# A change to a kernel

A Trainium2 kernel in Tile for eight cores. Each change is traced through the code before it is run; then its result is given, and at the end why.

## The inputs

From the reference program:

~~~python
D_MODEL = 1024
BATCH = 1
SEQ = 512
DEPTH = 2
N_A_LAYERS = DEPTH // 2
N_B_LAYERS = DEPTH - N_A_LAYERS
D_SSM = D_MODEL
SSM_GROUP = 16
N_GROUPS = D_SSM // SSM_GROUP
STATE = 64
N_HEADS = 16
HEAD_DIM = 64
D_ATT = N_HEADS * HEAD_DIM
D_FF = 2816
CONV_W = 3
Q_BLOCK = 128
EPS = 1e-6
DT_MIN = 1e-3
DT_MAX = 1e-1
kernel_name = "yoco_s5_stickbreaking_convffn"
_drawn_inputs = setup_float32
def setup_float32(seed: int = 0) -> dict:
    key = jax.random.key(0)
    ks = jax.random.split(key, 24)
    f32 = jnp.float32
    nrm = lambda k, shape, s: jax.random.normal(k, shape, f32) * s
    n_idx = jnp.arange(STATE, dtype=f32)
    return {
        "x": jax.random.normal(ks[0], (BATCH, SEQ, D_MODEL), f32),
        "norm_mix": 1.0 + nrm(ks[1], (DEPTH, D_MODEL), 0.02),
        "norm_ffn": 1.0 + nrm(ks[2], (DEPTH, D_MODEL), 0.02),
        "norm_kv": 1.0 + nrm(ks[3], (D_MODEL,), 0.02),
        "norm_final": 1.0 + nrm(ks[4], (D_MODEL,), 0.02),
        "ssm_w_in": nrm(ks[5], (N_A_LAYERS, D_MODEL, D_SSM), D_MODEL ** -0.5),
        "ssm_a_re": -0.5 * jnp.exp(nrm(ks[6], (N_A_LAYERS, N_GROUPS, STATE), 0.05)),
        "ssm_a_im": math.pi * n_idx + nrm(ks[7], (N_A_LAYERS, N_GROUPS, STATE), 0.01),
        "ssm_log_dt": jax.random.uniform(ks[8], (N_A_LAYERS, N_GROUPS), f32,
                                         minval=math.log(DT_MIN), maxval=math.log(DT_MAX)),
        "ssm_b_re": nrm(ks[9], (N_A_LAYERS, N_GROUPS, STATE, SSM_GROUP), (2 * SSM_GROUP) ** -0.5),
        "ssm_b_im": nrm(ks[10], (N_A_LAYERS, N_GROUPS, STATE, SSM_GROUP), (2 * SSM_GROUP) ** -0.5),
        "ssm_c_re": nrm(ks[11], (N_A_LAYERS, N_GROUPS, SSM_GROUP, STATE), (2 * STATE) ** -0.5),
        "ssm_c_im": nrm(ks[12], (N_A_LAYERS, N_GROUPS, SSM_GROUP, STATE), (2 * STATE) ** -0.5),
        "ssm_d": nrm(ks[13], (N_A_LAYERS, N_GROUPS, SSM_GROUP), 1.0),
        "ssm_w_glu": nrm(ks[14], (N_A_LAYERS, D_SSM, 2 * D_MODEL), D_SSM ** -0.5),
        "kv_w": nrm(ks[15], (D_MODEL, 2 * D_ATT), D_MODEL ** -0.5),
        "attn_w_q": nrm(ks[16], (N_B_LAYERS, D_MODEL, D_ATT), D_MODEL ** -0.5),
        "attn_w_o": nrm(ks[17], (N_B_LAYERS, D_ATT, D_MODEL), D_ATT ** -0.5),
        "ffn_w_up": nrm(ks[18], (DEPTH, D_MODEL, 2 * D_FF), D_MODEL ** -0.5),
        "ffn_conv_w": nrm(ks[19], (DEPTH, CONV_W, 1, D_FF), CONV_W ** -0.5),
        "ffn_conv_b": nrm(ks[20], (DEPTH, D_FF), 0.01),
        "ffn_w_down": nrm(ks[21], (DEPTH, D_FF, D_MODEL), D_FF ** -0.5),
    }
def setup_float32(seed=0):
    import zlib
    import numpy as np
    out = dict(_drawn_inputs(seed))
    spreads = {}
    factors = {'norm_mix': 5.397,
     'norm_ffn': 2.792,
     'norm_kv': 5.365,
     'norm_final': 2.871,
     'ssm_a_re': 8.0,
     'ssm_b_re': 3.203,
     'ssm_b_im': 3.168,
     'ssm_c_re': 3.215,
     'ssm_c_im': 3.161,
     'ffn_conv_b': 8.0}
    for name, (base, spread) in spreads.items():
        noise = np.random.default_rng([zlib.crc32(name.encode()), seed]).standard_normal(out[name].shape)
        drawn = base * np.exp(spread * noise) if base else spread * noise
        out[name] = __import__('jax').numpy.asarray(drawn.astype(out[name].dtype))
    for name, factor in factors.items():
        out[name] = (out[name] * factor).astype(out[name].dtype)
    return out
def setup_inputs():
    return {k: jnp.asarray(v).astype(jnp.bfloat16) for k, v in setup_float32(0).items()}
~~~

## The kernel

This version passes the check below.

~~~python
import math
from contextlib import ExitStack
import numpy as np
import concourse.bass as bass
from concourse import mybir
G8 = [list(range(8))]
ACT = mybir.ActivationFunctionType
ALU = mybir.AluOpType
BF = mybir.dt.bfloat16
F32 = mybir.dt.float32
HF = mybir.dt.float16
AX8 = ("core_a", "core_b", "hbm")
TWO_PI = 6.2831845
MAGIC = 12582912.0
def input_shard_spec():
    return {
        "ssm_w_in": (None, None, AX8),
        "ssm_a_re": (None, AX8, None),
        "ssm_a_im": (None, AX8, None),
        "ssm_log_dt": (None, AX8),
        "ssm_b_re": (None, AX8, None, None),
        "ssm_b_im": (None, AX8, None, None),
        "ssm_c_re": (None, AX8, None, None),
        "ssm_c_im": (None, AX8, None, None),
        "ssm_d": (None, AX8, None),
        "attn_w_q": (None, None, AX8),
        "ffn_conv_w": (None, None, None, AX8),
        "ffn_conv_b": (None, AX8),
        "ffn_w_down": (None, AX8, None),
    }
def _consts():
    p = np.arange(128)
    ident = np.eye(128)
    bmask = (p[:, None] // 16 == p[None, :] // 16).astype(np.float32)
    tri = -(p[:, None] >= p[None, :]).astype(np.float32)
    ones = -np.ones((128, 128), np.float32)
    cm = (p[:, None] < p[None, :]).astype(np.float32)
    bm = np.where(cm > 0, 0.0, -60000.0)
    perm = np.zeros((128, 128))
    perm[p[:64] + 64, p[:64]] = 1
    perm[p[:64], p[:64] + 64] = -1
    b16 = np.concatenate([ident, bmask, perm, tri, ones, cm, bm], 1)
    b16 = b16.astype(np.float16)
    sel32 = (p[:, None] % 32 == p[None, :] % 32).astype(np.float32)
    kv = np.tile(np.arange(9)[None, :], (128, 1))
    cv = np.tile((8 * np.arange(64))[None, :], (128, 1))
    sgn = np.where(p < 64, 1.0, -1.0)[:, None]
    even = ((p // 16) % 2 == 0).astype(np.float32)[:, None]
    hpi = np.full((128, 1), math.pi / 2)
    mhalf = np.full((128, 1), -0.5)
    f32 = np.concatenate([kv, cv, sgn, -sgn, even, 1 - even, hpi, mhalf, sel32], 1)
    return b16, f32.astype(np.float32)
def kernel(tc, ins, outs):
    nc = tc.nc
    out = outs[0]
    b16_np, f32_np = _consts()
    b16_d = nc.inline_tensor(b16_np, name="cst_b16")
    f32_d = nc.inline_tensor(f32_np, name="cst_f32")
    NF = f32_np.shape[1]
    pid = nc.sync.partition_id()
    with tc.sbuf_pool(name="sb", bufs=1) as sb:
        def T(shape, dt, name, tag=None, bufs=1):
            if tag is None:
                return sb.tile(shape, dt, name=name)
            return sb.tile(shape, dt, name=name, tag=tag, bufs=bufs)
        ET = mybir.EngineType
        cur = [None, None]
        stack = ExitStack()
        def scratch(name, engines=()):
            stack.close()
            if name:
                cur[0] = stack.enter_context(tc.sbuf_pool(name=name, bufs=1, reuse_waits="tile"))
                cur[1] = stack.enter_context(tc.psum_pool(name="p" + name, bufs=1, reuse_waits="tile"))
                stack.enter_context(tc.manual_schedule(engines=set(engines)))
        scratch("sc1", (ET.Pool, ET.SP, ET.PE, ET.DVE, ET.Activation))
        def S(shape, dt, name, tag=None, bufs=1):
            if tag is None:
                return cur[0].tile(shape, dt, name=name)
            return cur[0].tile(shape, dt, name=name, tag=tag, bufs=bufs)
        def PS(tag, shape=(128, 512), dt=F32, bufs=None):
            return cur[1].tile(list(shape), dt, name=tag, tag=tag, bufs=bufs or {"mm": 6, "acc": 2, "tr": 2, "b4": 1}[tag])
        V, A, P, TE, SY = nc.vector, nc.scalar, nc.gpsimd, nc.tensor, nc.sync
        cf = T([128, NF], F32, "cf")
        cb = T([128, 896], HF, "cb")
        x0 = T([64, 1024], BF, "x0")
        ldt = T([128, 8], BF, "ldt")
        rowsA, rowsN, rowsB = T([16, 128], BF, "rowsA"), T([16, 128], BF, "rowsN"), T([8, 128], BF, "rowsB")
        bst = T([128, 2, 8, 16], BF, "bst")
        cnat = T([128, 192], BF, "cnat")
        win = T([128, 8, 128], BF, "win")
        dcol = T([128, 1], BF, "dcol")
        crow = T([8, 352], BF, "crow")
        wglu = T([128, 8, 2048], BF, "wglu")
        xr = [T([128, 256], BF, f"xr{h}") for h in range(2)]
        wup = [T([128, 8, 2, 352], BF, f"wup{l}") for l in range(2)]
        wdn = [T([128, 3, 1024], BF, f"wdn{l}") for l in range(2)]
        wq = T([128, 8, 128], BF, "wq")
        wkv = T([128, 8, 2, 128], BF, "wkv")
        wo = T([128, 8, 1024], BF, "wo")
        gfin = T([128, 256], BF, "gfin")
        gnf = [T([128, 256], BF, f"gnf{l}") for l in range(2)]
        warm = T([128, 1], F32, "warm")
        V.memset(warm[:], 0.0)
        CA = [S([128, 9, 4, 48], HF, f"CA{i}") for i in range(2)]
        mm_ = [S([128, 8, 64], HF, f"m{i}") for i in range(2)]
        rho = S([128, 8, 64], F32, "rho")
        V.memset(rho[:, :, 0:1], 0.0)
        for i in range(2):
            V.memset(CA[i][:, :, :, 16:32], 0.0)
            V.memset(mm_[i][:, :, 0:1], 0.0)
        A.dma_start(out=rowsA[0:8, :], in_=ins["ssm_a_re"][0].unsqueeze(1).to_broadcast([8, 2, 64]))
        A.dma_start(out=rowsA[8:16, :], in_=ins["ssm_a_im"][0].unsqueeze(1).to_broadcast([8, 2, 64]))
        A.activation(warm[:], warm[:], ACT.Exp)
        P.dma_start(out=cb[:, 0:384], in_=b16_d[:, 0:384])
        P.dma_start(out=ldt[:], in_=ins["ssm_log_dt"][:, :].to_broadcast([128, 8]))
        for h in range(2):
            SY.dma_start(out=x0[32 * h:32 * h + 32, :], in_=ins["x"][0, bass.ds(pid * 32 + 256 * h, 32), :])
        P.dma_start(out=cf[:, 0:79], in_=f32_d[:, 0:79])
        P.dma_start(out=rowsN[:], in_=ins["norm_mix"].rearrange("l (k c) -> (l k) c", c=128))
        bre = ins["ssm_b_re"][0].rearrange("g p h -> p g h")
        bim = ins["ssm_b_im"][0].rearrange("g p h -> p g h")
        P.dma_start(out=cnat[:, 0:64], in_=ins["ssm_c_re"][0].rearrange("g h p -> (g h) p"))
        P.dma_start(out=cnat[:, 64:128], in_=ins["ssm_c_im"][0].rearrange("g h p -> (g h) p"))
        bld = [(bst[0:64, 0], bre), (bst[64:128, 0], bim), (bst[0:64, 1], bim), (bst[64:128, 1], bre)]
        wsrc = ins["ssm_w_in"][0].rearrange("(k p) c -> p k c", p=128)
        for k in range(0, 8, 4):
            SY.dma_start(out=win[:, k:k + 4, :], in_=wsrc[:, k:k + 4, :])
            SY.dma_start(out=bld[k // 2][0], in_=bld[k // 2][1])
            SY.dma_start(out=bld[k // 2 + 1][0], in_=bld[k // 2 + 1][1])
        def load_glu(k, c, n):
            return SY.dma_start(out=wglu[:, k, c:c + n], in_=ins["ssm_w_glu"][0, 128 * k:128 * k + 128, c:c + n])
        for i in range(3):
            load_glu(i // 2, 1024 * (i % 2), 1024)
        def after(d, gate):
            tc.add_manual_dep(d.ins, gate, mybir.DependencyInfo(mybir.DependencyClass.Sync, mybir.DependencyReason.DATA), reason="keeps the queue free for an exchange")
        def load_rest(gate):
            d = SY.dma_start(out=rowsB[0:8, :], in_=ins["norm_kv"].rearrange("(k c) -> k c", c=128))
            after(d, gate)
            SY.dma_start(out=crow[0:6, :], in_=ins["ffn_conv_w"].rearrange("l t o c -> (l t o) c"))
            SY.dma_start(out=crow[6:8, :], in_=ins["ffn_conv_b"][:, :])
            SY.dma_start(out=dcol[:], in_=ins["ssm_d"][0].rearrange("g h -> (g h)").unsqueeze(1))
            load_glu(1, 1024, 1024)
            for k in range(2, 8):
                load_glu(k, 0, 1024)
                load_glu(k, 1024, 1024)
            for h in range(2):
                for j in range(4):
                    SY.dma_start(out=xr[h][32 * j:32 * j + 32, :],
                                 in_=ins["x"][0, bass.ds(pid * 32 + 256 * h, 32), 256 * j:256 * j + 256])
            def load_row(dst, src, eng=SY):
                for j in range(4):
                    eng.dma_start(out=dst[32 * j:32 * j + 32, :], in_=src[256 * j:256 * j + 256].unsqueeze(0).to_broadcast([32, 256]))
            def load_up(l, v, gate=None):
                src = ins["ffn_w_up"][l].rearrange("(k p) c -> p k c", p=128)
                for k, n in ((0, 2), (2, 1), (3, 2), (5, 1), (6, 2)):
                    d = SY.dma_start(out=wup[l][:, k:k + n, v, :], in_=src[:, k:k + n, bass.ds(pid * 352 + 2816 * v, 352)])
                    if gate is not None:
                        after(d, gate)
                        gate = None
            def load_down(l, gate=None):
                for i in range(3):
                    n = 128 if i < 2 else 96
                    for c in range(0, 1024, 512):
                        d = SY.dma_start(out=wdn[l][0:n, i, c:c + 512], in_=ins["ffn_w_down"][l, 128 * i:128 * i + n, c:c + 512])
                        if gate is not None:
                            after(d, gate)
                            gate = None
            load_up(0, 0)
            load_up(0, 1)
            load_down(0)
            kvs = ins["kv_w"].rearrange("(k p) c -> p k c", p=128)
            qsrc = ins["attn_w_q"][0].rearrange("(k p) c -> p k c", p=128)
            for k in range(0, 8, 2):
                SY.dma_start(out=wq[:, k:k + 2, :], in_=qsrc[:, k:k + 2, :])
                SY.dma_start(out=wkv[:, k:k + 2, 0, :], in_=kvs[:, k:k + 2, bass.ds(pid * 128, 128)])
                SY.dma_start(out=wkv[:, k:k + 2, 1, :], in_=kvs[:, k:k + 2, bass.ds(pid * 128 + 1024, 128)])
            SY.dma_start(out=cb[:, 384:896], in_=b16_d[:, 384:896])
            for k in range(8):
                for c in range(0, 1024, 512):
                    SY.dma_start(out=wo[:, k, c:c + 512], in_=ins["attn_w_o"][0, 128 * k:128 * k + 128, c:c + 512])
            return load_row, load_up, load_down
        ident, bmask, perm, tri, mones, cmask, bneg = (cb[:, 128 * i:128 * i + 128] for i in range(7))
        kvec, cvec, sel32 = cf[:, 0:9], cf[:, 9:73], cf[:, 79:207]
        sgn, nsgn, mev, mod_, hpi, mhalf = (cf[:, 73 + i:74 + i] for i in range(6))
        def allgather(src, name, n, tag=None, dt=HF, stream=None):
            dst = S([128, 8, n], dt, name, tag, 3)
            with tc.collective(replica_groups=G8, shared_outs=[dst[:]], sems=1, stream=stream) as cc:
                inc = cc.remote_dma_broadcast_einops(dst[:], src, remote_sem=cc.sems[0], repeat="R p f -> S p R f")
                cc.wait_inc(cc.sems[0], inc, acquire=[dst[:]])
            return dst
        def alltoall(src, shape, pattern, name, sizes=None, tag=None, stream=None):
            dst = S(shape, HF, name, tag, 2)
            with tc.collective(replica_groups=G8, shared_outs=[dst[:]], sems=1, stream=stream) as cc:
                inc = cc.remote_dma_broadcast_einops(dst[:], src, remote_sem=cc.sems[0], rearrange=pattern, sizes=sizes)
                cc.wait_inc(cc.sems[0], inc, acquire=[dst[:]])
            return dst
        R, RN = T([128, 16], F32, "R"), T([128, 16], F32, "RN")
        pt = PS("tr")
        TE.matmul(pt[:, 0:16], rowsA[:, :], ident[0:16, 0:16], start=True, stop=True)
        V.tensor_copy(R[:], pt[:, 0:16])
        are, aim = R[:, 0:8], R[:, 8:16]
        g_nm0, g_nm1 = RN[:, 0:8], RN[:, 8:16]
        R2 = T([128, 8], F32, "R2")
        g_kv = R2[:, 0:8]
        cwt = T([128, 3, 8], F32, "cwt")
        def late_rows():
            pt = PS("tr")
            TE.matmul(pt[:, 0:8], rowsB[:, :], ident[0:8, 0:8], start=True, stop=True)
            V.tensor_copy(R2[:], pt[:, 0:8])
            pt = PS("tr")
            for i in range(3):
                n = 128 if i < 2 else 96
                TE.matmul(pt[0:n, 8 * i:8 * i + 8], crow[:, 128 * i:128 * i + n], ident[0:8, 0:8], start=True, stop=True, skip_group_check=True)
            V.tensor_copy(cwt[:, 0:2, :], pt[:, 0:16].rearrange("p (a b) -> p a b", a=2))
            V.tensor_copy(cwt[0:96, 2, :], pt[0:96, 16:24])
        def heat(n, tag="tr"):
            wt = PS(tag)
            for _ in range(n):
                TE.matmul(wt[:, 0:384], ident, cb[:, 0:384], start=True, stop=True)
        sq, f_, am, p1, p2 = (S([128, 2, 8], F32, n) for n in ("sq", "f", "am", "p1", "p2"))
        den = S([128, 8], F32, "den")
        araim = R[:, 0:16].rearrange("p (v g) -> p v g", v=2)
        V.tensor_tensor(sq[:], araim, araim, ALU.mult)
        V.tensor_tensor(den[:], sq[:, 0], sq[:, 1], ALU.add)
        V.reciprocal(den[:], den[:])
        heat(4)
        dt_ = S([128, 8], F32, "dt_")
        A.activation(dt_[:], ldt[:], ACT.Exp)
        ar, th = S([128, 8], F32, "ar"), S([128, 8], F32, "th")
        V.scalar_tensor_tensor(th[:], aim, 1.0 / (2 * math.pi), dt_[:], op0=ALU.mult, op1=ALU.mult)
        V.tensor_tensor(ar[:], are, dt_[:], ALU.mult)
        shk, shc = [128, 9, 8], [128, 8, 64]
        angk, rdk, mag = (S(shk, F32, n) for n in ("angk", "rdk", "mag"))
        angc, rdc = S(shc, F32, "angc"), S(shc, F32, "rdc")
        kb = kvec.unsqueeze(2).to_broadcast(shk)
        ss0, jk0 = S([64, 4], F32, "ss0"), S([64, 1024], F32, "jk0")
        A.activation(jk0[:, 0:512], x0[:, 0:512], ACT.Square, accum_out=ss0[:, 0:1])
        V.tensor_tensor_reduce(jk0[:, 512:1024], x0[:, 512:1024], x0[:, 512:1024], 1.0, 1024e-6, ALU.mult, ALU.add, ss0[:, 1:2])
        V.tensor_scalar(ss0[:, 2:3], ss0[:, 0:1], ss0[:, 1:2], 1.0 / 1024, op0=ALU.add, op1=ALU.mult)
        P.tensor_tensor(ss0[:, 3:4], ss0[:, 2:3], mhalf[0:64], ALU.pow)
        rs0 = ss0[:, 3:4]
        V.tensor_tensor(mag[:], ar[:].unsqueeze(1).to_broadcast(shk), kb, ALU.mult)
        A.activation(mag[:], mag[:], ACT.Exp)
        V.tensor_tensor(angk[:], th[:].unsqueeze(1).to_broadcast(shk), kb, ALU.mult)
        V.tensor_scalar(rdk[:], angk[:], MAGIC, MAGIC, op0=ALU.add, op1=ALU.subtract)
        V.tensor_tensor(angk[:], angk[:], rdk[:], ALU.subtract)
        prn = PS("acc")
        TE.matmul(prn[:, 0:16], rowsN[:, :], ident[0:16, 0:16], start=True, stop=True)
        V.tensor_copy(RN[:], prn[:, 0:16])
        heat(3)
        def cos_sin(ang, shape, name):
            cs = S([shape[0], 2] + shape[1:], F32, "cs" + name)
            ab = S(shape, F32, "ab" + name)
            A.activation(cs[:, 1], ang[:], ACT.Sin, scale=TWO_PI)
            A.activation(ab[:], ang[:], ACT.Abs)
            A.activation(cs[:, 0], ab[:], ACT.Sin, scale=-TWO_PI, bias=hpi)
            return cs
        csk = cos_sin(angk, shk, "k")
        h0 = T([64, 1024], HF, "h0")
        V.tensor_scalar(h0[:], x0[:], rs0, None, op0=ALU.mult)
        pt = PS("tr", (128, 1024), HF)
        for b in range(8):
            TE.transpose(pt[:, 64 * b:64 * b + 64], h0[:, 128 * b:128 * b + 128], ident[0:64, 0:64])
        V.tensor_tensor(angc[:], th[:].unsqueeze(2).to_broadcast(shc), cvec.unsqueeze(1).to_broadcast(shc), ALU.mult)
        V.tensor_copy(cnat[:, 128:192], cnat[:, 0:64])
        ptc = PS("tr")
        for v in range(2):
            TE.matmul(ptc[:, 128 * v:128 * v + 128], cnat[:, 64 * v:64 * v + 128], ident, start=True, stop=True, skip_group_check=True)
        h0T = [T([128, 8, 32], HF, f"h0T{h}") for h in range(2)]
        h0g = [S([128, 8, 256], HF, f"h0g{h}") for h in range(2)]
        for h in range(2):
            gate = V.tensor_tensor(h0T[h][:], pt[:, 0:512].rearrange("p (b h t) -> p h b t", b=8, h=2)[:, h],
                                   g_nm0.unsqueeze(2).to_broadcast([128, 8, 32]), ALU.mult)
        with tc.collective(replica_groups=G8, shared_outs=[h0g[0][:], h0g[1][:]], sems=2) as cc:
            incs = [cc.remote_dma_broadcast_einops(h0g[h][:], h0T[h][:].rearrange("p k t -> p (k t)"), remote_sem=cc.sems[h],
                                                   repeat="R p f -> S p R f") for h in range(2)]
            for h in range(2):
                cc.wait_inc(cc.sems[h], incs[h], acquire=[h0g[h][:]])
        load_row, load_up, load_down = load_rest(gate.ins.name)
        V.tensor_scalar(rdc[:], angc[:], MAGIC, MAGIC, op0=ALU.add, op1=ALU.subtract)
        ARI, ARh, ARx = S([128, 2, 9, 8], F32, "ARI"), S([128, 2, 9, 8], HF, "ARh"), S([128, 2, 8, 8, 16], HF, "ARx")
        V.tensor_tensor(ARI[:], csk[:], mag[:].unsqueeze(1).to_broadcast([128, 2, 9, 8]), ALU.mult)
        V.tensor_copy(ARh[:], ARI[:])
        XYc = S([128, 2, 8, 16], HF, "XYc")
        A.copy(ARx[:, 0], ARI[:, 0, 0:8, :].unsqueeze(3).to_broadcast([128, 8, 8, 16]))
        A.activation(XYc[:, 0].rearrange("p g h -> p (g h)"), ptc[:, 0:128], ACT.Copy, scale=sgn)
        A.mul(XYc[:, 1].rearrange("p g h -> p (g h)"), ptc[:, 128:256], -1.0)
        A.copy(ARx[:, 1], ARI[:, 1, 0:8, :].unsqueeze(3).to_broadcast([128, 8, 8, 16]))
        P.tensor_tensor(angc[:], angc[:], rdc[:], ALU.subtract)
        V.tensor_scalar(bst[:, 1], bst[:, 1], nsgn, None, op0=ALU.mult)
        V.tensor_scalar(am[:, 0], ARI[:, 0, 1, :], 1.0, None, op0=ALU.subtract)
        V.tensor_copy(am[:, 1], ARI[:, 1, 1, :])
        V.tensor_tensor(p1[:], am[:], are.unsqueeze(1).to_broadcast([128, 2, 8]), ALU.mult)
        V.tensor_tensor(p2[:], am[:], aim.unsqueeze(1).to_broadcast([128, 2, 8]), ALU.mult)
        V.tensor_tensor(f_[:, 0], p1[:, 0], p2[:, 1], ALU.add)
        V.tensor_tensor(f_[:, 1], p1[:, 1], p2[:, 0], ALU.subtract)
        V.tensor_tensor(f_[:], f_[:], den[:].unsqueeze(1).to_broadcast([128, 2, 8]), ALU.mult)
        m1, m2 = (S([128, 2, 8, 16], F32, f"bm{i}") for i in range(2))
        XY = S([128, 2, 8, 16], HF, "XY")
        for mt, v in ((m1, 0), (m2, 1)):
            V.tensor_tensor(mt[:], bst[:], f_[:, v, :].unsqueeze(1).unsqueeze(3).to_broadcast([128, 2, 8, 16]), ALU.mult)
        V.tensor_tensor(XY[:, 0], m1[:, 0], m2[:, 1], ALU.add)
        V.tensor_tensor(XY[:, 1], m1[:, 1], m2[:, 0], ALU.subtract)
        def ks(a, k):
            return a.unsqueeze(1).to_broadcast([128, k, 8, 16])
        def kg(v, k):
            return ARh[:, v, 0:k, :].unsqueeze(3).to_broadcast([128, k, 8, 16])
        c1, c2 = S([128, 9, 8, 16], HF, "c1"), S([128, 9, 8, 16], HF, "c2")
        P.tensor_tensor(c1[:], ks(XYc[:, 0], 9), kg(0, 9), ALU.mult)
        P.tensor_tensor(c2[:], ks(XYc[:, 1], 9), kg(1, 9), ALU.mult)
        P.tensor_copy(rho[:, :, 1:64], mag[:, 8, :].unsqueeze(2).to_broadcast([128, 8, 63]))
        csc = cos_sin(angc, shc, "c")
        cosT, sinT = csc[:, 0], csc[:, 1]
        q1, q2, AB = (S([128, 8, 8, 16], HF, n) for n in ("q1", "q2", "AB"))
        V.tensor_tensor(q1[:], ks(XY[:, 0], 8), ARx[:, 0], ALU.mult)
        V.tensor_tensor(q2[:], ks(XY[:, 1], 8), ARx[:, 1], ALU.mult)
        V.tensor_tensor(AB[:], q1[:], q2[:], ALU.add)
        heat(6)
        us, use = S([128, 8, 64], HF, "us"), S([128, 8, 2, 64], HF, "use")
        upp = [None, None]
        def umm(h):
            upp[h] = PS("acc")
            h0v = h0g[h][:].rearrange("p r (k t) -> p k r t", k=8)
            for k in range(8):
                TE.matmul(upp[h][:, 0:256].rearrange("p (r t) -> p r t", r=8), win[:, k, :], h0v[:, k], start=(k == 0), stop=(k == 7), skip_group_check=True)
        def uview(h):
            return upp[h][:, 0:256].rearrange("p (c r) -> p r c", r=8)
        W = S([128, 8, 192], HF, "W")
        umm(0)
        umm(1)
        A.activation(use[:, :, 0, 0:32], uview(0), ACT.Copy, scale=mev)
        V.tensor_scalar(use[:, :, 1, 0:32], uview(0), mod_, None, op0=ALU.mult)
        ptw = [PS("tr", (128, 4, 128), HF) for _ in range(2)]
        for k in range(8):
            TE.transpose(ptw[k // 4][:, k % 4, :], AB[:, k].rearrange("p g h -> p (g h)"), ident)
        A.activation(use[:, :, 0, 32:64], uview(1), ACT.Copy, scale=mev)
        V.tensor_scalar(use[:, :, 1, 32:64], uview(1), mod_, None, op0=ALU.mult)
        A.copy(W[:, 0:4, 0:128], ptw[0][:])
        V.tensor_copy(W[:, 4:8, 0:128], ptw[1][:])
        V.tensor_scalar(W[:, :, 128:192], W[:, :, 0:64], -1.0, None, op0=ALU.mult)
        pB = PS("b4", (128, 4, 512))
        for v in range(2):
            for r in range(8):
                for gp in range(4):
                    o = pB[:, gp, 0:256].rearrange("p (v e c) -> p v e c", v=2, e=2)[:, v]
                    TE.matmul(o, W[32 * gp:32 * gp + 32, 7 - r, 64 * v:64 * v + 128], use[32 * gp:32 * gp + 32, r],
                              start=(r == 0), stop=(r == 7), skip_group_check=True)
        for h in range(2):
            A.copy(us[:, :, 32 * h:32 * h + 32], uview(h))
        for e in range(2):
            V.tensor_tensor(CA[0][:, :, :, 32 * e:32 * e + 16],
                            c1[:].rearrange("p k (a e) h -> p k a e h", e=2)[:, :, :, e, :],
                            c2[:].rearrange("p k (a e) h -> p k a e h", e=2)[:, :, :, e, :], ALU.add)
        Kr, Kj = S([128, 8, 128], HF, "Kr"), S([128, 9, 128], HF, "Kj")
        dcf = S([128, 1], F32, "dcf")
        V.tensor_copy(dcf[:], dcol[:])
        V.tensor_scalar(Kj[:, 8, :], ident, dcf[:], None, op0=ALU.mult)
        for half in range(2):
            pk = PS("tr", (128, 4, 4, 2, 16))
            for e in range(2):
                TE.matmul(pk[:, :, :, e, :], XY[:, 0].rearrange("p g h -> p (g h)"), CA[0][:, 4 * half:4 * half + 4, :, 32 * e:32 * e + 16],
                          start=(e == 0), stop=True, skip_group_check=True)
            A.copy(Kr[:, half * 4:half * 4 + 4, :], pk[:].rearrange("p j a e h -> p j (a e h)"))
            P.tensor_tensor(Kj[:, 4 * half:4 * half + 4, :], Kr[:, 4 * half:4 * half + 4, :], bmask.unsqueeze(1).to_broadcast([128, 4, 128]), ALU.mult)
        P.dma_start(out=cf[:, 79:207], in_=f32_d[:, 79:207])
        load_row(gnf[0], ins["norm_ffn"][0], P)
        for kk in range(0, 9, 3):
            px = PS("tr", (128, 3, 4, 2, 16))
            for e in range(2):
                TE.matmul(px[:, :, :, e, :], perm, CA[0][:, kk:kk + 3, :, 32 * e:32 * e + 16], start=(e == 0), stop=True, skip_group_check=True)
            o = CA[1][:, kk:kk + 3, :, :]
            for e in range(2):
                A.copy(o[:, :, :, 32 * e:32 * e + 16], px[:, :, :, e, :])
        gl = T([128, 1], F32, "gl")
        A.activation(gl[:], warm[:], ACT.Gelu_apprx_tanh)
        Bt, Bu, St = (S([128, 8, 64], F32, n) for n in ("Bt", "Bu", "St"))
        pv = pB[:, :, 0:256].rearrange("p g (v e c) -> p v g e c", e=2, v=2)
        for t, v, tb in ((Bt, 0, cosT), (Bu, 1, sinT)):
            V.tensor_tensor(t[:].rearrange("p (g e) c -> p g e c", e=2), pv[:, v], tb.rearrange("p (g e) c -> p g e c", e=2), ALU.mult)
        V.tensor_tensor(Bt[:], Bt[:], Bu[:], ALU.add)
        V.tensor_tensor_scan(St[:].rearrange("p g c -> p (g c)"), rho[:].rearrange("p g c -> p (g c)"),
                             Bt[:].rearrange("p g c -> p (g c)"), 0.0, ALU.mult, ALU.add)
        for i, tb in enumerate((cosT, sinT)):
            V.tensor_tensor(mm_[i][:, :, 1:64], tb[:, :, 0:63], St[:, :, 0:63], ALU.mult)
        heat(2)
        yp = PS("acc")
        ypv = yp[:].rearrange("p (r c) -> p r c", r=8)
        TE.matmul(ypv[:], Kj[:, 8, :], us[:], start=True, stop=False, skip_group_check=True)
        for j in range(8):
            TE.matmul(ypv[:, j:8, :], Kj[:, j, :], us[:, 0:8 - j, :], start=False, stop=False, skip_group_check=True)
        for i in range(2):
            for r in range(8):
                for e in range(2):
                    for gp in range(4):
                        TE.matmul(ypv[32 * gp:32 * gp + 32, r, :], CA[i][:, r + 1, gp, 16 * e:16 * e + 32],
                                  mm_[i][:, 2 * gp + e, :], start=False, stop=(i == 1 and e == 1), skip_group_check=True)
        ysb = T([128, 8, 2, 4, 8], HF, "ysb")
        for h in range(2):
            A.activation(ysb[:, :, h], yp[:].rearrange("p (r h s c) -> p h s c r", r=8, h=2, s=8)[:, h], ACT.Gelu_apprx_tanh)
        yg = T([128, 8, 64], HF, "yg")
        with tc.collective(replica_groups=G8, shared_outs=[yg[:]], sems=1, stream=1) as cc:
            inc = cc.remote_dma_broadcast_einops(yg[:], ysb[:].rearrange("p s h c r -> p s (h c r)"), remote_sem=cc.sems[0], rearrange="R p S f -> S p R f")
            cc.wait_inc(cc.sems[0], inc, acquire=[yg[:]])
        scratch("sc2", (ET.Pool, ET.SP, ET.PE, ET.DVE, ET.Activation))
        xs = [None, None]
        wqs, wks, wvs = (T([128, 8, 128], HF, n) for n in ("wqs", "wks", "wvs"))
        def fold():
            P.tensor_tensor(wqs[:], wq[:], g_nm1.unsqueeze(2).to_broadcast([128, 8, 128]), ALU.mult)
            P.tensor_tensor(wks[:], wkv[:, :, 0, :], g_kv.unsqueeze(2).to_broadcast([128, 8, 128]), ALU.mult)
            P.tensor_tensor(wvs[:], wkv[:, :, 1, :], g_kv.unsqueeze(2).to_broadcast([128, 8, 128]), ALU.mult)
        def rowpack(lhs, w, base, pz, c0):
            for k in range(8):
                for j in range(4):
                    TE.matmul(pz[32 * j:32 * j + 32, c0:c0 + 256], lhs(k), w[:, k, base + 256 * j:base + 256 * j + 256],
                              start=(k == 0), stop=(k == 7), skip_group_check=True)
        gz, sqs, hbs, hv, rss = {}, {}, {}, {}, {}
        def glu(h):
            gz[h] = PS("mm")
            for k in range(8):
                for j in range(4):
                    TE.matmul(gz[h][32 * j:32 * j + 32, :].rearrange("p (v c) -> p v c", v=2), yg[:, k, 32 * h:32 * h + 32],
                              wglu[:, k, :].rearrange("p (v c) -> p v c", v=2)[:, :, 256 * j:256 * j + 256], start=(k == 0), stop=(k == 7), skip_group_check=True)
        def glu2(h):
            z = gz[h]
            sg = T([128, 256], F32, f"sg{h}")
            A.activation(sg[:], z[:, 256:512], ACT.Tanh, scale=0.5)
            V.scalar_tensor_tensor(sg[:], sg[:], 1.0, z[:, 0:256], op0=ALU.add, op1=ALU.mult)
            x1 = T([128, 256], F32, f"x1{h}")
            V.scalar_tensor_tensor(x1[:], sg[:], 0.5, xr[h][:], op0=ALU.mult, op1=ALU.add)
            xs[h] = x1
        def nsq(h, name):
            junk = S([128, 256], HF, "junk" + name, "junk", 2)
            ss = T([128, 1], F32, "ss" + name)
            A.activation(junk[:], xs[h][:], ACT.Square, accum_out=ss[:])
            sqs[h] = ss
        def nsqv(h, name):
            junk = S([128, 256], F32, "jv" + name, "jv", 1)
            sqs[h] = ss = T([128, 1], F32, "ss" + name)
            V.tensor_tensor_reduce(junk[:], xs[h][:], xs[h][:], 1.0, 0.0, ALU.mult, ALU.add, ss[:])
        xts = {}
        def ncast(h, name, gain=None):
            xh = T([128, 256], HF, "xh" + name)
            if gain is None:
                V.tensor_copy(xh[:], xs[h][:])
            else:
                V.tensor_tensor(xh[:], xs[h][:], gain[:], ALU.mult)
            hbs[h] = xh
        def ntr(h):
            pt = PS("tr", (128, 1024), HF)
            for b in range(2):
                TE.transpose(pt[:, 128 * b:128 * b + 128], hbs[h][:, 128 * b:128 * b + 128], ident)
            xts[h] = T([128, 256], HF, f"xt{h}", f"xt{h}", 2)
            A.copy(xts[h][:], pt[:, 0:256])
        def nsel(h, name, n=32):
            pt = PS("tr")
            TE.matmul(pt[:, 0:1], sel32, sqs[h][:], start=True, stop=True)
            nt = T([128, 2], F32, "nt" + name)
            V.tensor_scalar(nt[:, 0:1], pt[:, 0:1], 1.0 / 1024, 1e-6, op0=ALU.mult, op1=ALU.add)
            P.tensor_tensor(nt[:, 1:2], nt[:, 0:1], mhalf, ALU.pow)
            rss[h] = nt[:, 1:2]
        def ngo(h, name, send=None):
            pr = PS("tr")
            TE.matmul(pr[:, 0:32], rss[h][0:32].to_broadcast([32, 128]), sel32[0:32, 0:32], start=True, stop=True)
            hT = T([128, 8, 32], HF, "hT" + name)
            V.tensor_tensor(hT[:].rearrange("p (j b) t -> p j b t", j=4), xts[h][:].rearrange("p (b j t) -> p j b t", b=2, j=4),
                            pr[:, 0:32].unsqueeze(1).unsqueeze(1).to_broadcast([128, 4, 2, 32]), ALU.mult)
            if send is None:
                g = allgather(hT[:].rearrange("p k t -> p (k t)"), "g" + name, 256, "gx", stream=h)
            else:
                g = send(hT[:].rearrange("p k t -> p (k t)"))
            hv[h] = g[:].rearrange("p r (k t) -> p r k t", k=8)
        gprev = [None] * 3
        acts, parts, rvs, sms = {}, {}, {}, {}
        gus, acs, gss, gates = {}, {}, {}, {}
        def table(func):
            A.activation(gl[:], warm[:], func)
        def upmm(l, h, i, v):
            n = 128 if i < 2 else 96
            gus[l, h, i, v] = PS("mm")
            for k in range(8):
                TE.matmul(gus[l, h, i, v][0:n, 0:256].rearrange("p (r t) -> p r t", r=8),
                          wup[l][:, k, v, 128 * i:128 * i + n], hv[h][:, :, k, :],
                          start=(k == 0), stop=(k == 7), skip_group_check=True)
        def upg(l, h, i):
            n = 128 if i < 2 else 96
            upmm(l, h, i, 0)
            gs = S([128, 258], F32, f"gs{l}{h}{i}", "gs", 6)
            if h == 0:
                V.memset(gs[0:n, 0:2], 0.0)
            else:
                V.tensor_copy(gs[0:n, 0:2], gss[l, 0, i][0:n, 256:258])
            A.copy(gs[0:n, 2:258], gus[l, h, i, 0][0:n, 0:256])
            gss[l, h, i] = gs
        def upc1(l, h, i):
            n = 128 if i < 2 else 96
            acs[l, h, i] = ac = S([128, 256], F32, f"ac{l}{h}{i}", "ac", 4)
            V.tensor_scalar(ac[0:n], gss[l, h, i][0:n, 2:258], cwt[0:n, i, 3 * l + 2:3 * l + 3], cwt[0:n, i, 6 + l:7 + l], op0=ALU.mult, op1=ALU.add)
        def upv2(l, h, i):
            n = 128 if i < 2 else 96
            gs, ac = gss[l, h, i], acs[l, h, i]
            for tap in (1, 0):
                V.scalar_tensor_tensor(ac[0:n], gs[0:n, tap:tap + 256], cwt[0:n, i, 3 * l + tap:3 * l + tap + 1], ac[0:n], op0=ALU.mult, op1=ALU.add)
        def ups(l, h, i):
            n = 128 if i < 2 else 96
            A.activation(acs[l, h, i][0:n], acs[l, h, i][0:n], ACT.Silu)
        def upc2(l, h, i):
            upv2(l, h, i)
            ups(l, h, i)
        def upc(l, h, i):
            upc1(l, h, i)
            upc2(l, h, i)
        def upm(l, h, i):
            n = 128 if i < 2 else 96
            at = S([128, 256], HF, f"at{l}{h}{i}", "at", 6)
            gates[l, h, i] = V.tensor_tensor(at[0:n].rearrange("p (a s t) -> p s a t", a=2, s=8),
                            acs[l, h, i][0:n].rearrange("p (s a t) -> p s a t", s=8, a=2),
                            gus[l, h, i, 1][0:n, 0:256].rearrange("p (s a t) -> p s a t", s=8, a=2), ALU.mult)
            acts[l, h, i] = at
        def up(l, h, i):
            upg(l, h, i)
            upmm(l, h, i, 1)
            upc(l, h, i)
            upm(l, h, i)
        def down(l, h, c, own=None):
            if own is not None:
                part = own[:].rearrange("p (j a) c -> p j a c", a=2)
            else:
                if c == 0:
                    parts[l, h] = S([128, 4, 2, 256], HF, f"part{l}{h}", "part", 2)
                part = parts[l, h][:, 2 * c:2 * c + 2]
            for a in range(2):
                pd = PS("mm")
                for i in range(3):
                    n = 128 if i < 2 else 96
                    TE.matmul(pd[:], acts[l, h, i][0:n, 128 * a:128 * a + 128],
                              wdn[l][0:n, i, 512 * c:512 * c + 512], start=(i == 0), stop=(i == 2))
                eng = V.tensor_copy if a else A.copy
                eng(part[:, :, a, :], pd[:].rearrange("p (j c) -> p j c", j=2))
        def send(l, h):
            rvs[l, h] = alltoall(parts[l, h][:].rearrange("p j a c -> p (j a c)"), [128, 8, 256], "R (S t) (q c) -> S (q t) R c",
                                 f"rv{l}{h}", sizes={"q": 8, "t": 16}, tag="rv", stream=h)
        def summ(l, h, q0=0, q1=128):
            if q0 == 0:
                sms[h] = PS("mm")
            sm = sms[h]
            for r in range(8):
                TE.matmul(sm[q0:q1, 0:256], ident[q0:q1, q0:q1], rvs[l, h][q0:q1, r, :], start=(r == 0), stop=(r == 7), skip_group_check=True)
            if q1 < 128:
                return
            if (l, h) != (1, 0):
                xsum(l, h)
        def xsum(l, h):
            sm = sms[h]
            xn = T([128, 256], F32, f"xf{l}{h}")
            gates[l, h] = V.tensor_tensor(xn[:], sm[:, 0:256], xs[h][:], ALU.add)
            xs[h] = xn
        kT = T([128, 512], HF, "kT")
        vv = T([128, 4, 128], HF, "vv")
        qTs, zs, Ls, vTs, ops, obs = {}, {}, {}, {}, {}, {}
        def proj(h, w, pz, c0):
            for k in range(8):
                TE.matmul(pz[:, c0:c0 + 256].rearrange("p (r t) -> p r t", r=8), w[:, k, :], hv[h][:, :, k, :],
                          start=(k == 0), stop=(k == 7), skip_group_check=True)
        def qproj(h):
            qp = PS("mm")
            proj(h, wqs, qp, 0)
            qTs[h] = T([128, 256], HF, f"qT{h}")
            A.mul(qTs[h][:], qp[:, 0:256], 0.125)
        def kproj(h):
            kp = PS("mm")
            proj(h, wks, kp, 0)
            V.tensor_copy(kT[:, 256 * h:256 * h + 256], kp[:, 0:256])
        def vproj(h):
            vp = PS("mm")
            proj(h, wvs, vp, 0)
            vTs[h] = T([128, 256], HF, f"vT{h}")
            A.copy(vTs[h][:], vp[:, 0:256])
        def vtr(h):
            pt = PS("tr", (128, 1024), HF)
            for a in range(2):
                TE.transpose(pt[:, 128 * a:128 * a + 128], vTs[h][:, 128 * a:128 * a + 128], ident)
            V.tensor_copy(vv[:, 2 * h:2 * h + 2, :], pt[:, 0:256].rearrange("p (a c) -> p a c", a=2))
        def diag2(ap):
            return ap.rearrange("p (b c) -> p b c", c=128)[:, 0::2, :]
        def score(h, n, q):
            z = PS("mm")
            zs[h, n, q] = z
            dg = q == h
            wd = 384 if dg else 512
            s0 = 256 * q
            kk = kT[64 * n:64 * n + 64, :]
            qq = qTs[h][64 * n:64 * n + 64, :]
            TE.matmul(z[:, 0:256], kk[:, s0:s0 + 128], qq, start=True, stop=True, skip_group_check=True)
            TE.matmul(z[:, 256:wd], kk[:, s0 + 128:s0 + 256], qq[:, 128:256] if dg else qq, start=False, stop=True, skip_group_check=True)
            nm = f"{h}{n}{q}"
            L = S([128, 512], HF, "L" + nm, "L", 6)
            A.activation(L[:, 0:wd], z[:, 0:wd], ACT.Softplus)
            Ls[h, n, q] = L
        def maskL(h, n):
            L = Ls[h, n, h]
            if True:
                V.scalar_tensor_tensor(diag2(L[:, 0:384]), diag2(L[:, 0:384]), 60000.0, cmask.unsqueeze(1).to_broadcast([128, 2, 128]), op0=ALU.min, op1=ALU.mult)
        def weigh(h, n, q):
            z, L = zs[h, n, q], Ls[h, n, q]
            dg = q == h
            wd = 384 if dg else 512
            def acc(o, w, r):
                TE.matmul(o, w, r, start=False, stop=True, skip_group_check=True)
            if dg:
                acc(diag2(z[:, 0:384]), ident, bneg.unsqueeze(1).to_broadcast([128, 2, 128]))
            acc(z[:, 0:wd], tri, L[:, 0:wd])
            if dg:
                acc(z[:, 128:256], mones, L[:, 256:384])
            else:
                acc(z[:, 0:256], mones, L[:, 256:512])
                L1 = Ls[h, n, 1]
                acc(z[:].rearrange("p (e t) -> p e t", e=2), mones, L1[:, 0:256].unsqueeze(1).to_broadcast([128, 2, 256]))
                acc(z[:].rearrange("p (e t) -> p e t", e=2)[:, :, 128:256], mones, L1[:, 256:384].unsqueeze(1).to_broadcast([128, 2, 128]))
            w = S([128, 512], HF, f"w{h}{n}{q}", "w", 4)
            A.activation(w[:, 0:wd], z[:, 0:wd], ACT.Exp)
            return w
        def apply(h, n, q, w, first, last):
            if (h, 0) not in ops:
                ops[h, 0] = PS("tr")
            o = ops[h, 0][64 * n:64 * n + 64, :]
            vn = vv[:, :, 64 * n:64 * n + 64]
            TE.matmul(o[:, 0:256], vn[:, 2 * q, :], w[:, 0:256], start=first, stop=False, skip_group_check=True)
            if q == h:
                TE.matmul(o[:, 128:256], vn[:, 2 * q + 1, :], w[:, 256:384], start=False, stop=last, skip_group_check=True)
            else:
                TE.matmul(o[:, 0:256], vn[:, 2 * q + 1, :], w[:, 256:512], start=False, stop=last, skip_group_check=True)
        def osend(h):
            ob = T([128, 8, 32], HF, f"ob{h}")
            V.tensor_copy(ob[:], ops[h, 0][:, 0:256].rearrange("p (s t) -> p s t", s=8))
            obs[h] = alltoall(ob[:], [128, 8, 32], "R p S f -> S p R f", f"og{h}", stream=h)
        def oproj(h):
            wp = PS("mm")
            rowpack(lambda k: obs[h][:, k, :], wo, 0, wp, 0)
            x3 = T([128, 256], F32, f"x3{h}")
            gates["x3", h] = V.tensor_tensor(x3[:], wp[:, 0:256], xs[h][:], ALU.add)
            xs[h] = x3
        fin = {}
        def fsend(h):
            fy = S([128, 256], HF, f"fy{h}")
            gates["fy", h] = V.tensor_tensor(fy[:], xs[h][:], gfin[:], ALU.mult)
            gy, gr = S([128, 8, 256], HF, f"fg{h}", "gx", 3), S([128, 8], F32, f"fr{h}")
            with tc.collective(replica_groups=G8, shared_outs=[gy[:], gr[:]], sems=2, stream=h) as cc:
                i0 = cc.remote_dma_broadcast_einops(gy[:], fy[:], remote_sem=cc.sems[0], repeat="R p f -> S p R f")
                nsel(h, f"d{h}", 1)
                i1 = cc.remote_dma_broadcast_einops(gr[:].unsqueeze(2), rss[h], remote_sem=cc.sems[1], repeat="R p f -> S p R f")
                cc.wait_inc(cc.sems[0], i0, acquire=[gy[:]])
                cc.wait_inc(cc.sems[1], i1, acquire=[gr[:]])
            fin[h] = gy, gr
        def finish(h):
            gy, gr = fin[h]
            fo = S([128, 8, 256], BF, f"fo{h}")
            for r in range(8):
                if r < 5:
                    V.tensor_scalar(fo[:, r], gy[:, r], gr[:, r:r + 1], None, op0=ALU.mult)
                else:
                    A.mul(fo[:, r], gy[:, r], gr[:, r:r + 1])
            for j in range(4):
                (A if h and j % 2 else SY).dma_start(
                    out=out[0, 256 * h:256 * h + 256, 256 * j:256 * j + 256].rearrange("(r t) c -> t r c", r=8),
                    in_=fo[32 * j:32 * j + 32, :, :])
        late_rows()
        heat(6)
        glu(0)
        glu(1)
        glu2(0)
        nsq(0, "a0")
        ncast(0, "a0", gnf[0])
        ntr(0)
        nsel(0, "a0")
        heat(3)
        ngo(0, "a0")
        heat(5)
        glu2(1)
        nsq(1, "a1")
        table(ACT.Silu)
        ncast(1, "a1", gnf[0])
        ntr(1)
        nsel(1, "a1")
        heat(3)
        ngo(1, "a1")
        fold()
        upg(0, 0, 0)
        upmm(0, 0, 0, 1)
        upc(0, 0, 0)
        upm(0, 0, 0)
        for i in range(1, 3):
            up(0, 0, i)
        up(0, 1, 0)
        down(0, 0, 0)
        down(0, 0, 1)
        send(0, 0)
        up(0, 1, 1)
        upg(0, 1, 2)
        summ(0, 0)
        load_up(1, 0, gates[0, 0].ins.name)
        load_row(gnf[1], ins["norm_ffn"][1])
        nsq(0, "b0")
        ncast(0, "b0", None)
        upc1(0, 1, 2)
        upmm(0, 1, 2, 1)
        ntr(0)
        nsel(0, "b0")
        upc2(0, 1, 2)
        table(ACT.Softplus)
        heat(3)
        ngo(0, "b0")
        upm(0, 1, 2)
        heat(3)
        down(0, 1, 0)
        down(0, 1, 1)
        send(0, 1)
        qproj(0)
        kproj(0)
        vproj(0)
        score(0, 0, 0)
        score(0, 1, 0)
        maskL(0, 0)
        maskL(0, 1)
        table(ACT.Exp)
        summ(0, 1)
        nsqv(1, "b1")
        ncast(1, "b1", None)
        vtr(0)
        nsel(1, "b1")
        ntr(1)
        w0 = weigh(0, 0, 0)
        w1 = weigh(0, 1, 0)
        table(ACT.Softplus)
        apply(0, 0, 0, w0, True, True)
        apply(0, 1, 0, w1, True, True)
        obs[0], gb1 = T([128, 8, 32], HF, "og0"), S([128, 8, 256], HF, "gb1", "gx", 3)
        with tc.collective(replica_groups=G8, shared_outs=[obs[0][:], gb1[:]], sems=2, stream=0) as cc:
            ob = T([128, 8, 32], HF, "ob0")
            V.tensor_copy(ob[:], ops[0, 0][:, 0:256].rearrange("p (s t) -> p s t", s=8))
            i0 = cc.remote_dma_broadcast_einops(obs[0][:], ob[:], remote_sem=cc.sems[0], rearrange="R p S f -> S p R f")
            i1 = []
            def bsend(src):
                i1.append(cc.remote_dma_broadcast_einops(gb1[:], src, remote_sem=cc.sems[1], repeat="R p f -> S p R f"))
                return gb1
            ngo(1, "b1", bsend)
            cc.wait_inc(cc.sems[0], i0, acquire=[obs[0][:]])
            cc.wait_inc(cc.sems[1], i1[0], acquire=[gb1[:]])
        heat(4)
        oproj(0)
        load_up(1, 1, gates["x3", 0].ins.name)
        nsq(0, "c0")
        ncast(0, "c0", gnf[1])
        qproj(1)
        ntr(0)
        nsel(0, "c0")
        kproj(1)
        ngo(0, "c0")
        vproj(1)
        score(1, 0, 1)
        score(1, 1, 1)
        score(1, 0, 0)
        score(1, 1, 0)
        table(ACT.Exp)
        maskL(1, 0)
        maskL(1, 1)
        vtr(1)
        w = {}
        w[0, 1] = weigh(1, 0, 1)
        w[1, 1] = weigh(1, 1, 1)
        upg(1, 0, 0)
        w[0, 0] = weigh(1, 0, 0)
        w[1, 0] = weigh(1, 1, 0)
        upc1(1, 0, 0)
        upv2(1, 0, 0)
        table(ACT.Silu)
        upmm(1, 0, 0, 1)
        for n in range(2):
            apply(1, n, 1, w[n, 1], True, False)
            apply(1, n, 0, w[n, 0], False, True)
        osend(1)
        ups(1, 0, 0)
        upm(1, 0, 0)
        upg(1, 0, 1)
        upc1(1, 0, 1)
        upv2(1, 0, 1)
        oproj(1)
        nsq(1, "c1")
        ncast(1, "c1", gnf[1])
        ups(1, 0, 1)
        upmm(1, 0, 1, 1)
        upg(1, 0, 2)
        ntr(1)
        nsel(1, "c1")
        upm(1, 0, 1)
        upc1(1, 0, 2)
        upmm(1, 0, 2, 1)
        ngo(1, "c1")
        upc2(1, 0, 2)
        upm(1, 0, 2)
        load_down(1, gates["x3", 1].ins.name)
        load_row(gfin, ins["norm_final"])
        down(1, 0, 0)
        down(1, 0, 1)
        send(1, 0)
        up(1, 1, 0)
        upg(1, 1, 1)
        upc(1, 1, 1)
        summ(1, 0)
        xsum(1, 0)
        nsq(0, "d0")
        upmm(1, 1, 1, 1)
        upm(1, 1, 1)
        fsend(0)
        upg(1, 1, 2)
        upc(1, 1, 2)
        upmm(1, 1, 2, 1)
        heat(2)
        upm(1, 1, 2)
        dst = S([128, 8, 256], HF, "rv11", "rv", 2)
        rvs[1, 1] = dst
        pt2 = [S([128, 4, 256], HF, f"pt2{c}") for c in range(2)]
        with tc.collective(replica_groups=G8, shared_outs=[dst[:]], sems=2, stream=1) as cc:
            for c in range(2):
                down(1, 1, c, pt2[c])
                inc = cc.remote_dma_broadcast_einops(dst[64 * c:64 * c + 64], pt2[c][:].rearrange("p j c -> p (j c)"), remote_sem=cc.sems[c],
                                                     rearrange="R (S t) (q c) -> S (q t) R c", sizes={"q": 4, "t": 16})
            for c in range(2):
                cc.wait_inc(cc.sems[c], inc, acquire=[dst[64 * c:64 * c + 64]])
        finish(0)
        heat(8)
        summ(1, 1, 0, 64)
        summ(1, 1, 64, 128)
        nsq(1, "d1")
        fsend(1)
        finish(1)
        scratch(None)
~~~

## The check

Each version is built for the chip and then run in the instruction-level simulator with its race detector on. The run must end, and the outputs must be finite and agree with the reference within bounds. A version can fail by a data race, a semaphore race, a deadlock, NaN or inf, wrong values, a read of memory that it has not written, or a refusal by the build. The simulator fills memory that was never written with NaN and refuses most reads of bytes that still belong to an earlier tile. Tile gives a tile its slot at its first write; tiles of one tag take their slots in the order in which the code first writes them, while other ready work may be reordered; a deadlock over slots is found when the kernel is built. The race detector takes semaphore waits and drains, with what follows from them, as order. Queue order serves between TensorE's matmuls and transposes, except in the row-tile case below; on another engine it does not order a compute instruction's write after an earlier compute instruction's read, whatever the distance. It also counts as data races, when nothing orders them, two engines on one PSUM bank and 32-partition quadrant, reads included; two matmuls from different row tiles of one tiling mode into one bank and quadrant; and two Pool instructions in which different Q7 cores both read or both write the same 16 partitions, the cores being counted from each operand's start partition. A wait on an engine's compute instruction covers its earlier compute instructions. Most reads of SBUF or PSUM bytes last written under another tensor's name are refused, padding included.

## Change 1, to the kernel above

~~~diff
--- before.py
+++ after.py
@@ -481,9 +481,8 @@
                 TE.matmul(gus[l, h, i, v][0:n, 0:256].rearrange("p (r t) -> p r t", r=8),
                           wup[l][:, k, v, 128 * i:128 * i + n], hv[h][:, :, k, :],
                           start=(k == 0), stop=(k == 7), skip_group_check=True)
-        def upg(l, h, i):
+        def upe(l, h, i):
             n = 128 if i < 2 else 96
-            upmm(l, h, i, 0)
             gs = S([128, 258], F32, f"gs{l}{h}{i}", "gs", 6)
             if h == 0:
                 V.memset(gs[0:n, 0:2], 0.0)
@@ -491,6 +490,9 @@
                 V.tensor_copy(gs[0:n, 0:2], gss[l, 0, i][0:n, 256:258])
             A.copy(gs[0:n, 2:258], gus[l, h, i, 0][0:n, 0:256])
             gss[l, h, i] = gs
+        def upg(l, h, i):
+            upmm(l, h, i, 0)
+            upe(l, h, i)
         def upc1(l, h, i):
             n = 128 if i < 2 else 96
             acs[l, h, i] = ac = S([128, 256], F32, f"ac{l}{h}{i}", "ac", 4)
@@ -521,7 +523,18 @@
             upmm(l, h, i, 1)
             upc(l, h, i)
             upm(l, h, i)
-        def down(l, h, c, own=None):
+        pds = {}
+        def dmm(l, h, c, a, i):
+            n = 128 if i < 2 else 96
+            TE.matmul(pds[l, h, c, a][:], acts[l, h, i][0:n, 128 * a:128 * a + 128],
+                      wdn[l][0:n, i, 512 * c:512 * c + 512], start=(i == 0), stop=(i == 2), skip_group_check=True)
+        def down1(l, h):
+            for c in range(2):
+                for a in range(2):
+                    pds[l, h, c, a] = PS("mm")
+                    for i in range(2):
+                        dmm(l, h, c, a, i)
+        def down2(l, h, c, own=None):
             if own is not None:
                 part = own[:].rearrange("p (j a) c -> p j a c", a=2)
             else:
@@ -529,13 +542,9 @@
                     parts[l, h] = S([128, 4, 2, 256], HF, f"part{l}{h}", "part", 2)
                 part = parts[l, h][:, 2 * c:2 * c + 2]
             for a in range(2):
-                pd = PS("mm")
-                for i in range(3):
-                    n = 128 if i < 2 else 96
-                    TE.matmul(pd[:], acts[l, h, i][0:n, 128 * a:128 * a + 128],
-                              wdn[l][0:n, i, 512 * c:512 * c + 512], start=(i == 0), stop=(i == 2))
+                dmm(l, h, c, a, 2)
                 eng = V.tensor_copy if a else A.copy
-                eng(part[:, :, a, :], pd[:].rearrange("p (j c) -> p j c", j=2))
+                eng(part[:, :, a, :], pds[l, h, c, a][:].rearrange("p (j c) -> p j c", j=2))
         def send(l, h):
             rvs[l, h] = alltoall(parts[l, h][:].rearrange("p j a c -> p (j a c)"), [128, 8, 256], "R (S t) (q c) -> S (q t) R c",
                                  f"rv{l}{h}", sizes={"q": 8, "t": 16}, tag="rv", stream=h)
@@ -690,10 +699,11 @@
         upm(0, 0, 0)
         for i in range(1, 3):
             up(0, 0, i)
+        down1(0, 0)
+        down2(0, 0, 0)
+        down2(0, 0, 1)
+        send(0, 0)
         up(0, 1, 0)
-        down(0, 0, 0)
-        down(0, 0, 1)
-        send(0, 0)
         up(0, 1, 1)
         upg(0, 1, 2)
         summ(0, 0)
@@ -707,12 +717,11 @@
         nsel(0, "b0")
         upc2(0, 1, 2)
         table(ACT.Softplus)
-        heat(3)
+        down1(0, 1)
         ngo(0, "b0")
         upm(0, 1, 2)
-        heat(3)
-        down(0, 1, 0)
-        down(0, 1, 1)
+        down2(0, 1, 0)
+        down2(0, 1, 1)
         send(0, 1)
         qproj(0)
         kproj(0)
@@ -767,9 +776,10 @@
         w = {}
         w[0, 1] = weigh(1, 0, 1)
         w[1, 1] = weigh(1, 1, 1)
-        upg(1, 0, 0)
+        upmm(1, 0, 0, 0)
         w[0, 0] = weigh(1, 0, 0)
         w[1, 0] = weigh(1, 1, 0)
+        upe(1, 0, 0)
         upc1(1, 0, 0)
         upv2(1, 0, 0)
         table(ACT.Silu)
@@ -788,19 +798,20 @@
         ncast(1, "c1", gnf[1])
         ups(1, 0, 1)
         upmm(1, 0, 1, 1)
-        upg(1, 0, 2)
         ntr(1)
         nsel(1, "c1")
         upm(1, 0, 1)
+        upg(1, 0, 2)
         upc1(1, 0, 2)
         upmm(1, 0, 2, 1)
         ngo(1, "c1")
         upc2(1, 0, 2)
         upm(1, 0, 2)
+        down1(1, 0)
         load_down(1, gates["x3", 1].ins.name)
         load_row(gfin, ins["norm_final"])
-        down(1, 0, 0)
-        down(1, 0, 1)
+        down2(1, 0, 0)
+        down2(1, 0, 1)
         send(1, 0)
         up(1, 1, 0)
         upg(1, 1, 1)
@@ -814,14 +825,14 @@
         upg(1, 1, 2)
         upc(1, 1, 2)
         upmm(1, 1, 2, 1)
-        heat(2)
         upm(1, 1, 2)
+        down1(1, 1)
         dst = S([128, 8, 256], HF, "rv11", "rv", 2)
         rvs[1, 1] = dst
         pt2 = [S([128, 4, 256], HF, f"pt2{c}") for c in range(2)]
         with tc.collective(replica_groups=G8, shared_outs=[dst[:]], sems=2, stream=1) as cc:
             for c in range(2):
-                down(1, 1, c, pt2[c])
+                down2(1, 1, c, pt2[c])
                 inc = cc.remote_dma_broadcast_einops(dst[64 * c:64 * c + 64], pt2[c][:].rearrange("p j c -> p (j c)"), remote_sem=cc.sems[c],
                                                      rearrange="R (S t) (q c) -> S (q t) R c", sizes={"q": 4, "t": 16})
             for c in range(2):
~~~

### Trace

1. The hunks in order.
   - `upg` is split into `upmm(l, h, i, 0)` plus `upe`, which writes tag "gs" (6 slots) and reads a PSUM tile of tag "mm".
   - `down` becomes `dmm`, `down1` and `down2`. `down1` opens four "mm" tiles and runs i = 0 and 1. `down2` runs i = 2 and evacuates. `skip_group_check=True` is added.
   - Layer 0, half 0: the down and `send(0, 0)` now precede `up(0, 1, 0)`.
   - Layer 0, half 1: `heat(3)` is removed twice and `down1(0, 1)` is put before `ngo(0, "b0")`.
   - `upg(1, 0, 0)` is split, with `upe(1, 0, 0)` after two more `weigh` calls.
   - `upg(1, 0, 2)` moves after `upm(1, 0, 1)`.
   - `down1(1, 0)` is inserted before `load_down(1, ...)`.
   - `heat(2)` is removed and `down1(1, 1)` is inserted before `rv11` and the collective.

2. Split of `upg`. Every remaining call of `upg` runs `upmm` then `upe`, as the old body did. `upe` reads `gus[l, h, i, 0]`, which `upmm` assigns first. For h = 1 it also reads `gss[l, 0, i]`, set by the half-0 call. At the only separate use, `upmm(1, 0, 0, 0)` precedes `upe(1, 0, 0)`, and `upc1(1, 0, 0)` follows it, so the key `gss[1, 0, 0]` exists when read.

3. Accumulation in `down1`/`down2`. For c = 0, a = 0: i = 0 has `start=True`, i = 1 has neither flag, and i = 2, issued later in `down2`, has `stop=True`. Between them three other tiles are opened with `start=True`. Do those clear the bits of the first? The Trainium skill's PSUM page states that a first matmul clears bits only in the 2 KiB bank and quadrants it writes. Each "mm" tile is [128, 512] fp32, 128 partitions by 2 KiB, a whole bank, so four tiles lie in four banks and the sums survive the gap. Pending groups in different banks do not meet.

4. Bank count. Tags in the second scratch pool are "mm" with 6 and "tr" with 2, eight banks in all; "acc" and "b4" are not used there. `down1` holds 4 of the 6.
   - `down1(0, 0)`: all layer-0 half-0 `gus` tiles were consumed by `upe` and `upm` before it. 4 of 6.
   - `down1(0, 1)`: `gus[0, 1, 2, 1]` waits for `upm(0, 1, 2)`, which follows. `gus[0, 1, 2, 0]` was copied by `upe`, and `sms[0]` was read by `xsum`. So 1 + 4 = 5 of 6. `ngo` in between takes only "tr". No later "mm" tile is asked for before `upm` and `down2` release these, so no cycle forms.
   - `down1(1, 0)` comes after `upm(1, 0, 2)`: 4 of 6.
   - `down1(1, 1)` comes after `upm(1, 1, 2)`: 4 of 6. `summ(1, 1)` comes after both `down2` calls.

5. Operands of `down1(0, h)`. `acts[0, 0, 0]` and `acts[0, 0, 1]` come from `upm` in the preceding `up` calls. For h = 1, `acts[0, 1, 0]` and `acts[0, 1, 1]` come from `up(0, 1, 0)` and `up(0, 1, 1)`, both before. `wdn[0]` is loaded by `load_down(0)` inside `load_rest`, called far earlier. All three i slices, with n = 128, 128 and 96, have writers first.

6. Moving `up(0, 1, 0)` after `send(0, 0)`. It reads `hv[1]` from `ngo(1, "a1")`, still before it. Tag "at" has 6 slots and layer 0 writes exactly six; "ac" has 4, and each is read by its own `upm` shortly after. Tag order stays 00x, 010, 011, 012. `send(0, 0)` reads `parts[0, 0]`, filled by both `down2` calls with c = 0 then c = 1.

7. The attention hunk. Four `z` tiles of half 1 plus `gus[1, 0, 0, 0]` make 5 "mm" tiles, the same as with the old order, and `upmm(1, 0, 0, 1)` is a sixth. The fifth's copy now follows two `Exp` activations on the same engine, and none of those `weigh` calls opens an "mm" tile. `upg(1, 0, 1)` comes after all `weigh` reads, so freed banks exist.

8. Moving `upg(1, 0, 2)` below `upm(1, 0, 1)`. `upc1(1, 0, 2)` follows it directly, so the "gs" tile is written first. `ntr` and `nsel` use "tr" tiles only.

9. `down1(1, 0)`: who writes `wdn[1]` before it? The new lines stand as `down1(1, 0)`, then `load_down(1, gates["x3", 1].ins.name)`. `dmm(1, 0, c, a, i)` reads `wdn[l][0:n, i, 512 * c:512 * c + 512]` with l = 1. First trip: c = 0, a = 0, i = 0 reads `wdn[1][0:128, 0, 0:512]`. The last of the eight reads `wdn[1][0:128, 1, 512:1024]`.
   The tile is created by `wdn = [T([128, 3, 1024], BF, f"wdn{l}") for l in range(2)]`, which writes nothing. `load_down` is called twice in all: `load_down(0)` in `load_rest`, which fills the separate tile `wdn0`, and `load_down(1, ...)`, which now comes after the matmuls. No other line writes `wdn[1]`.

10. Could dependency tracking still put the DMA first? Accesses are tracked in the order the code issues them. A matmul traced before the DMA has no earlier write to depend on; the later DMA instead becomes a write after that read, and must wait for it. The gate on `gates["x3", 1]` only delays the first DMA further. The order is therefore firm: eight matmuls take a weight operand whose 2 × 1024 bf16 columns on 128 partitions hold nothing. Since a slot comes with the first write, this tile does not even have its slot when first read.
    `down2(1, 0, c)` reads slice i = 2 after `load_down(1)` and is sound, but the sums it joins already rest on unwritten operands.

11. Remaining places. `down1(1, 1)` comes after `load_down(1)`, so its weights are written. `dst` and `pt2` are first written after it, unaffected. The removed `heat` calls wrote a "tr" tile that nothing read, so no wait that another instruction needs goes with them.

12. Weighing. Only step 9 leaves a fault, and it is on every schedule: matmuls of the second layer's down projection read `wdn[1]` slices 0 and 1 before any writer. The slots, banks and accumulation groups close. NaN downstream is the consequence if the read were let through, but the unwritten read itself comes first. The forecast is a failure by a read of memory never written.

Verdict before the run: it reads memory that it has not written, or goes out of bounds (chance of passing: 2 in 100).

### Result

The version read memory that it had not written, or went out of bounds.

~~~text
concourse.bass_interp.WorkerFailure: Worker process crashed during simulation: 1 (exit code 1), 2 (exit code 1), 3 (exit code 1), 4 (exit code 1), 5 (exit code 1), 6 (exit code 1), 7 (exit code 1), 8 (exit code 1)
Worker 1 raised RuntimeError: Attempt to read data for sbuf tensor wdn1_125 (id: 24) accessed memory that's uninitialized
(The other workers' errors are in this exception's `raised`, and on stderr.)
~~~

## Trying a fix

Step 9 of the trace found this: `wdn1_125` in worker 1's message is likely the tile `wdn1`, that is `wdn[1]`, which `down1(1, 0)` reads before `load_down(1, ...)` writes it. The repair must put that load first; the other three `down1` calls already follow theirs.

~~~diff
--- before.py
+++ after.py
@@ -808,6 +808,6 @@
         upc2(1, 0, 2)
         upm(1, 0, 2)
+        load_down(1, gates["x3", 1].ins.name)
         down1(1, 0)
-        load_down(1, gates["x3", 1].ins.name)
         load_row(gfin, ins["norm_final"])
         down2(1, 0, 0)
~~~

The six DMAs of `load_down(1, ...)` cover every slice of `wdn[1]` that the eight early matmuls read, and those now wait for them. Their gate, `x3` of half 1, is produced in `oproj(1)`, so no cycle arises. `down1(1, 0)` still holds 4 of 6 "mm" banks. The remaining risk is a fault in the other moved lines that the crash hid; the worst bank counts there are 5 and 6 of 6, and none closes a cycle. Chance of passing: 91 in 100.

The patched version passed the check.

The pass confirms that `wdn[1]` is written before `down1(1, 0)` reads it; the swap was the only edit, so it was tested alone, in the simulator and not on a chip. It cures the fault: the reads now depend on the DMAs. It gives up no part of the change. The load could also stand higher, anywhere below `oproj(1)`, which sets its gate.

## Why change 1 failed

The rule comes from the message: a matmul's read of SBUF never written is refused. Tile orders accesses as they are traced, so a read gets no producer from a DMA that the code issues later.

In the passing kernel `down(1, 0, 0)` stood after `load_down(1, ...)`, and that order alone protected these operands.

By the code a chip would be harmed too (not run): the matmuls would multiply leftover bytes, and `send(1, 0)` would spread the sums to every core.

The trace in hindsight. One detail of step 5 is false: `acts[0, 0, 0]` comes from the separate line `upm(0, 0, 0)`, not from an `up` call. That line still precedes `down1(0, 0)`, so the step's conclusion stands.

Steps 9 and 10 decided the case, and they hold on the ordering of the read and the DMA.

Recounted: 4, 5, 4 and 4 of the 6 "mm" banks are held around the four `down1` calls, and six "at" tiles are written in layer 0.

The pass of the patched version supports the closings on banks, accumulation groups, the moved `upg` and the removed `heat` calls in the simulator; it settles nothing about the chip.

To carry over. When part of a function is split off and called earlier, list each operand it reads, per layer index, and check that every write that fills what it reads, a load or a compute result, is still issued above the new call: Tile cannot make a read wait for a write traced after it.
